# A change to a kernel

A Trainium2 kernel in raw Bass. Each change is traced through the code before it is run; then its result is given, and at the end why.

## The inputs

From the reference program:

~~~python
D_MODEL = 1024
BATCH = 1
SEQ = 1024
DEPTH = 2
CHUNK = 64
HEAD_DIM = 64
GROUP_WIDTH = D_MODEL // 4
N_HEADS = GROUP_WIDTH // HEAD_DIM
ROPE_THETA = 10000.0
NEG_INF = -1e30
A_PREV_CHUNKS = 8
REL_CLIP = 128
MLA_NOPE_DIM = HEAD_DIM
MLA_ROPE_DIM = HEAD_DIM // 2
MLA_V_DIM = HEAD_DIM
MLA_Q_RANK = 192
MLA_KV_RANK = 128
Q_BLOCK = 128
SWA_WINDOW = 128
SWA_PREV_CHUNKS = SWA_WINDOW // CHUNK
SWA_KV_HEADS = 2
MEM_LEN = 256
MEM_HEADS = 4
SPLIT_WIDTHS = (
    GROUP_WIDTH, GROUP_WIDTH, GROUP_WIDTH, GROUP_WIDTH,
    MLA_Q_RANK, MLA_KV_RANK, MLA_ROPE_DIM, GROUP_WIDTH,
    GROUP_WIDTH, SWA_KV_HEADS * HEAD_DIM, SWA_KV_HEADS * HEAD_DIM, GROUP_WIDTH,
    GROUP_WIDTH, GROUP_WIDTH,
)
PROJ_WIDTH = sum(SPLIT_WIDTHS)
DEPTH_2 = 1
GRID_W = 64
N_HEADS_2 = 16
HEAD_DIM_2 = D_MODEL // N_HEADS_2
ATTN_WIDTH = N_HEADS_2 * HEAD_DIM_2
WIN_ROWS = 8
WIN_COLS = 16
Q_COLS = 16
K_COLS = 32
N_CBLK = GRID_W // Q_COLS
LRU_WIDTH = D_MODEL
LRU_BLOCKS = 16
LRU_C = 8.0
def setup_inputs(seed=0):
    out = dict(first_inputs(seed))
    for name, value in second_inputs(seed + 1).items():
        if name != "x":
            out[name + "_2"] = value
    return out
def setup_inputs(seed=0):
    import zlib
    import numpy as np
    out = dict(_drawn_inputs(seed))
    spreads = {}
    factors = {'mem': 2.896,
     'rel_bias': 7.273,
     'mla_q_norm': 8.0,
     'w_uq': 3.219,
     'mla_kv_norm': 8.0,
     'swa_sinks': 8.0,
     'w_mem_kv': 2.833,
     'norm_ffn1_2': 6.227,
     'norm_mix_2': 6.011,
     'lru_b_gates_2': 4.571,
     'q_norm_2': 8.0,
     'k_norm_2': 8.0,
     'rel_pos_bias_2': 27.309,
     'norm_ffn2_2': 25.14,
     'conv_b_2': 5.188}
    for name, (base, spread) in spreads.items():
        noise = np.random.default_rng([zlib.crc32(name.encode()), seed]).standard_normal(out[name].shape)
        drawn = base * np.exp(spread * noise) if base else spread * noise
        out[name] = __import__('jax').numpy.asarray(drawn.astype(out[name].dtype))
    for name, factor in factors.items():
        out[name] = (out[name] * factor).astype(out[name].dtype)
    return out
~~~

## The kernel

This version passes the check below. Parts that the changes do not touch are left out, as marked.

~~~python
from contextlib import ExitStack
import numpy as np
import concourse.bass as bass
from concourse import mybir
F32 = mybir.dt.float32
I32 = mybir.dt.int32
HI = mybir.dt.float16
LO = mybir.dt.bfloat16
HI_MAX = 65504.0
ACT = mybir.ActivationFunctionType
ALU = mybir.AluOpType
AX = mybir.AxisListType
P = 128
D = 1024
T = 1024
KT = D // P
TT = T // P
HALF = 512
# ... lines 19 to 25 left out
FT = D_FF // P
# ... lines 27 to 29 left out
PLAIN_F = 4
BLOCKS = FT - PLAIN_F
# ... lines 32 to 61 left out
NS_COLS = 26
# ... lines 63 to 226 left out
    for turn in range(-1, MIX_TURNS):
# ... lines 228 to 272 left out
def tiles_before(section, turn, t):
    base, per = TILE_BASE[section]
    return turn * per[t % 4] + (base[t % 4] + t // 4)
# ... lines 276 to 281 left out
def build(nc, io):
    ctx = ExitStack()
    with ctx:
# ... lines 285 to 288 left out
        XT = sb("residual", [P, KT * T])
        XP = sb("operand", [P, 2, KT * T], HI)
        RAW = sb("panel_raw", [P, 2, 1024])
        WP = sb("panel_parts", [P, 2, 2, 1024], HI)
        STAT = sb("stats", [P, 2 * T])
# ... lines 294 to 296 left out
        LC = sb("layer_cols", [P, LAYERS, NL_COLS])
        SC = sb("second_cols", [P, NS_COLS])
# ... lines 299 to 302 left out
        NM = sb("neg_max", [P, 8])
# ... lines 304 to 314 left out
        def parts(start, cols):
            v = arena(start, cols)
            return v.bitcast(HI)[:, 0:cols], v.bitcast(LO)[:, cols:2 * cols]
# ... lines 318 to 339 left out
        MEMP = (R1[2].bitcast(HI), GATES[7].bitcast(LO))
        BQ, BK = [XT[:, n * T:(n + 1) * T] for n in range(4)], [XT[:, n * T:(n + 1) * T] for n in range(4, 8)]
# ... lines 342 to 345 left out
        XH, XL = XP[:, 0], XP[:, 1].bitcast(LO)
        AP_ = parts(0, FT * T)
        SIL = [arena(22528 + 1024 * s, 1024) for s in range(2)]
        AF = [arena(24576 + 1024 * s, 1024) for s in range(2)]
        SQ = [arena(26624 + 1024 * s, 1024) for s in range(2)]
        GAINED, SQSUM, ROOT = [SIL[1], AF[1]], STAT[:, 0:T], STAT[:, T:2 * T]
# ... lines 352 to 362 stand in the diff
            return v.bitcast(HI)[:, 0:HALF], v.bitcast(LO)[:, HALF:2 * HALF]
        WSLOT = [slot_parts(EX[:, 2048 + HALF * n:2048 + HALF * (n + 1)]) for n in range(5)] + \
            [(WP[:, n // 2, n % 2, 0:HALF], WP[:, n // 2, n % 2, HALF:1024].bitcast(LO)) for n in range(4)] + \
            [slot_parts(XT[:, HALF * n:HALF * (n + 1)]) for n in range(4)]
        NSLOTS = len(WSLOT)
        S_EARLY, S_LATE = arena(16384, 3 * HALF), XT[:, 2048:2048 + 3 * HALF]
        S1C = [XT[:, 3584 + HALF * n:3584 + HALF * (n + 1)] for n in range(2)]
        U2, U3, FACT = XT[:, 4608:5120], XT[:, 5120:5632], XT[:, 5632:6656]
        SILH = [XT[:, 6656:7168], XT[:, 7168:7680]]
        DOWN_HOME = [(EXR[:, 1024 * n:1024 * (n + 1)].bitcast(HI)[:, 0:1024], EXR[:, 1024 * n:1024 * (n + 1)].bitcast(LO)[:, 1024:2048]) for n in range(2)]
        HOME = {"av0": parts(12288, 1024), "mq0": parts(5120, 1024)}
# ... lines 374 to 410 left out
        tile_ready = [sem(f"tile_ready{s}") for s in range(4)]
        tile_taken = [sem(f"tile_taken{s}") for s in range(4)]
# ... lines 413 to 435 left out
        x_split = sem("x_split")
# ... lines 437 to 464 left out
        ffn_spilled = sem("ffn_spilled")
# ... lines 466 to 470 left out
        product_done = sem("product_done")
        first_kept = sem("first_product_kept")
        evicted = sem("block_evicted")
        half_silu = sem("half_silu")
        normed = sem("operand_normed")
        term_hi = sem("term_hi")
        term_clipped = sem("term_clipped")
        term_ready = sem("term_ready")
        term_ready_pool = sem("term_ready_pool")
# ... lines 480 to 522 left out
        def tview(base, k):
            return base[:, k * T:(k + 1) * T]
# ... lines 525 to 596 left out
        def block_of(idx, b):
            return (idx - 1) * BLOCKS + b
        def raw_block(b):
            v = EXR.rearrange("p (j c) -> p j c", j=2) if b % 2 == 0 else RAW
            return v[:, 0, 0:HALF], v[:, 0, HALF:1024], v[:, 1, 0:HALF], v[:, 1, HALF:1024]
        def sums_of(b):
            v = S_EARLY if PLAIN_F + b < 9 else S_LATE
            return v[:, 0:HALF], v[:, HALF:2 * HALF], v[:, 2 * HALF:3 * HALF]
        def weight_source(b, i):
# ... lines 606 to 611 stand in the diff
        def _(sp):
            def panel(section, turn, n, src, cols=1024):
                s = panel_slot(section, n)
                sp.wait_ge(panel_split[s], panels_before(section, turn, n) + 1)
                sp.dma_start(RAW[:, s, 0:cols], src).then_inc(panel_loaded[s], 16)
            def constants():
                for dst, name in ((ident, "ident"), (RC, "rope_cols"), (ones, "ones"), (SC, "scols"),
# ... lines 619 to 647 left out
            def residual_back(l, tiles):
                for k in tiles:
                    src = io["xT"][:, k, :] if l == 0 else spill[k]
                    sp.dma_start(tview(XT, k), src).then_inc(x_back[k], 16)
            for l in range(LAYERS):
# ... lines 653 to 659 left out
                else:
# ... lines 661 to 666 left out
                    for k in range(KT):
                        sp.wait_ge(affine_done, (l - 1) * KT + k + 2)
                        sp.dma_start(spill[k], tview(XT, k)).then_inc(layer_spilled, 16)
# ... lines 670 to 689 left out
            def ffn(idx):
# ... lines 691 to 693 left out
                for b in range(BLOCKS):
# ... lines 695 to 697 left out
                    elif b == 1:
                        for j in (2, 3):
                            sp.wait_ge(panel_split[panel_slot(f"gu{idx}", j)], panels_before(f"gu{idx}", PLAIN_F // 2 - 1, j) + 2)
                    else:
                        sp.wait_ge(weight_lo, 7 * block_of(idx, b - 1))
# ... lines 703 to 705 left out
                sp.wait_ge(weight_lo, 7 * BLOCKS * idx)
                for i in range(2):
                    for j in range(12):
                        c = FF_GROUPS[j % 3][1] * P
                        panel(f"down{idx}", i, j, io[f"wdn{idx}"][i, j][:, 0:c], c)
                        if (i, j) == (0, 3):
                            sp.wait_ge(act_split, FT * idx)
                            for k in range(KT):
                                sp.dma_start(tview(XT, k), spill[k]).then_inc(x_loaded[k], 16)
# ... lines 715 to 727 left out
            sp.wait_ge(tile_taken[3], tiles_before("down1", 2, 3))
# ... lines 729 to 731 left out
            sp.wait_ge(x_split, 8 * LAYERS + 16)
            bias(0)
            for j in range(MIX_TURNS):
# ... lines 735 to 738 left out
                else:
# ... lines 740 to 742 left out
                    for k in (0, 1, 2, 4, 5, 6, 7):
                        sp.dma_start(tview(XT, k), spill[k]).then_inc(x_loaded[k], 16)
# ... lines 745 to 747 left out
            with sp.Fori(0, 2) as i:
                for j in range(4):
                    sp.wait_ge(tile_taken[j], tiles_before("down2", i, j) + 1)
                    sp.dma_start(io["out"][i, j], XT[:, bass.ds((i * 4 + j) * T, T)]).then_inc(stored, 16)
            sp.wait_ge(stored, 16 * 8)
        @block.gpsimd
        def _(pool):
            steps = [0]
            def chained(ins):
                steps[0] += 1
                ins.then_inc(pool_step, 1)
                pool.wait_ge(pool_step, steps[0])
# ... lines 760 to 763 left out
            def panel(section, turn, n, cols, used, home=None, halves=False):
                s = panel_slot(section, n)
                hi, lo = home or (WP[:, s, 0], WP[:, s, 1].bitcast(LO))
# ... lines 767 to 771 left out
                if halves:
                    chained(nc.gpsimd.tensor_scalar(hi[:, 0:HALF], RAW[:, s, 0:HALF], HI_MAX, -HI_MAX, ALU.min, ALU.max))
                    nc.gpsimd.tensor_tensor(lo[:, 0:HALF], RAW[:, s, 0:HALF], hi[:, 0:HALF], ALU.subtract).then_inc(first_half_split, 1)
                c = slice(first, cols)
                chained(nc.gpsimd.tensor_scalar(hi[:, c], RAW[:, s, c], HI_MAX, -HI_MAX, ALU.min, ALU.max))
                nc.gpsimd.tensor_tensor(lo[:, c], RAW[:, s, c], hi[:, c], ALU.subtract).then_inc(panel_split[s], 1)
# ... lines 778 to 800 left out
            def scale(n, group):
# ... lines 802 to 844 left out
            def ffn(idx):
# ... lines 846 to 849 left out
                panel(f"gu{idx}", 0, 3, 1024, tile_done(f"gu{idx}", 0, 1))
                for i in range(1, PLAIN_F // 2):
                    restart()
                    for j in range(4):
                        if j >= 2:
                            used = tile_done(f"gu{idx}", i, j - 2)
                        else:
                            used = turn_before(f"gu{idx}", i, j + 2)
                        panel(f"gu{idx}", i, j, 1024, used)
                def weight_rest(b, i):
                    n = 7 * block_of(idx, b) + i
# ... lines 861 to 876 stand in the diff
                for i in range(2):
                    restart()
                    for j in range(12):
                        o = j - 2
                        before = 8 * i + ((idx - 1) * 16 + 1)
                        if o < 0 and i == 0:
                            pool.wait_ge(weight_lo, 7 * block_of(idx, BLOCKS))
# ... lines 884 to 918 left out
            def scale(n):
# ... lines 920 to 949 left out
        def _(pe):
            opened(pe, [*tile_ready, down_used])
            def acquire(section, turn, t):
                pe.wait_ge(tile_taken[t % 4], tiles_before(section, turn, t))
# ... lines 954 to 958 left out
            def product(out, stat, mov, first, last, skip=False):
                nc.tensor.matmul(out, stat[0], mov[0], start=first, stop=False, skip_group_check=skip)
                nc.tensor.matmul(out, stat[0], mov[1], start=False, stop=False, skip_group_check=skip)
                return nc.tensor.matmul(out, stat[1], mov[0], start=False, stop=last, skip_group_check=skip)
            def pick(pair, rows, cols):
                return pair[0][rows, cols], pair[1][rows, cols]
            ALL = slice(0, P)
# ... lines 966 to 979 left out
            def layer_piece(name, l, c):
# ... lines 981 to 996 left out
                if name[0] == "u":
# ... lines 998 to 1009 left out
                    if name[1] == "k":
                        product(dst, pick(w, ALL, slice(n * P, (n + 1) * P)), pick(KVN, ALL, cc), True, True).then_inc(done, 1)
# ... lines 1012 to 1093 left out
            def slot_scores_of(n, g):
# ... lines 1095 to 1113 left out
                if s.branch == "a":
                    q, kk = [q_of(s, u) for u in s.units], [k_of(s, u) for u in s.units]
                    s0, s1 = [score_cols(s, u) for u in s.units]
# ... lines 1117 to 1163 left out
            for l in range(LAYERS):
# ... lines 1165 to 1203 left out
                plain(dst, ones, XSUM).then_inc(tile_ready[3], 1)
                pe.wait_ge(slot_gated, (l + 1) * NSLOT)
                var = acquire("ln", l, layer_t["var"])
                for n in range(8):
# ... lines 1208 to 1216 left out
                    m.then_inc(tile_ready[t % 4], 1)
# ... lines 1218 to 1222 left out
                m.then_inc(tile_ready[2], 1)
            X0 = 8 * LAYERS
            def ffn(idx, xbase, before=None):
                def gu(i, j, home=None):
                    dst = acquire(f"gu{idx}", i, j)
                    w = weights(f"gu{idx}", i, j)
                    w = home or w
# ... lines 1230 to 1236 stand in the diff
                for k in range(KT):
                    if before and k + 2 < KT:
                        before(k + 2)
                    pe.wait_ge(x_split, xbase + k + 1)
# ... lines 1241 to 1247 stand in the diff
                dst = acquire(f"rms{idx}", 0, 3)
                pe.wait_ge(square_added, 7 * idx)
                plain(dst, ones, SQSUM).then_inc(tile_ready[3], 1)
                gu(0, 3)
                for i in range(1, PLAIN_F // 2):
                    for j in range(4):
                        gu(i, j)
                def block(b):
                    n = block_of(idx, b)
                    banks = block_banks(b)
# ... lines 1258 to 1288 stand in the diff
                    block(b)
                for i in range(2):
                    for j in range(4):
# ... lines 1292 to 1302 stand in the diff
                                w = DOWN_HOME[g]
                            pe.wait_ge(act_split, FT * (idx - 1) + k0 + nk)
                            for c in (0, HALF):
                                for k in range(nk):
                                    m = product(dst[:, c:c + HALF], pick(w, ALL, slice(k * P, (k + 1) * P)),
                                                pick(AP_, ALL, slice((k0 + k) * T + c, (k0 + k) * T + c + HALF)),
                                                g == 0 and k == 0, g == 2 and k == nk - 1)
                            m.then_inc(tile_ready[j] if g == 2 else down_used, 1)
# ... lines 1311 to 1391 left out
            pe.wait_ge(tile_taken[0], tiles_before("down1", 2, 0))
            wq = mix_weights("q", 0)
            for k in range(KT):
                pe.wait_ge(x_split, X0 + 8 + k + 1)
# ... lines 1396 to 1401 left out
            plain(dst, ones, STAT[:, 0:T]).then_inc(tile_ready[2], 1)
# ... lines 1403 to 1445 left out
        def _(act):
            steps = [0]
            def chained(ins):
                steps[0] += 1
                ins.then_inc(act_step, 1)
                act.wait_ge(act_step, steps[0])
# ... lines 1452 to 1459 left out
            def copy(dst, src, scale=1.0):
                return nc.scalar.activation(dst, src, ACT.Copy, scale=scale)
# ... lines 1462 to 1475 left out
            def keep_layer(at):
                for piece in LPIECE_ENDS.get(at, ()):
# ... lines 1478 to 1481 left out
                    if name == "av0" and c == 0:
                        act.wait_ge(first_key_ready, l + 1)
                        copy(AK[0], SCO[:, 0:T]).then_inc(first_key_kept, 1)
# ... lines 1485 to 1487 left out
                    if name[1] == "g":
# ... lines 1489 to 1493 left out
                        nc.scalar.activation(g, src, ACT.Tanh, scale=0.5).then_inc(gate_tanh, 1)
# ... lines 1495 to 1509 left out
                    elif name[:2] in ("bq", "bk"):
                        if name == "bq0" and c == 0:
                            act.wait_ge(x_split, 8 * (l + 1))
# ... lines 1513 to 1550 left out
            def slot_keep(n, g):
                _, s = SLOTS[n]
                for b, c0, blocks in s.chunks[g]:
                    if b == 0:
# ... lines 1555 to 1558 left out
                        copy(PTL[g][:, c0:c0 + w], TRB[0][:, 0:w]).then_inc(slot_kept[0], 1)
            def tables(n):
# ... lines 1561 to 1565 left out
                nc.scalar.activation(sin, sin, ACT.Sin, scale=RC[:, 4 + n:5 + n]).then_inc(rope_tab, 1)
            for l in range(LAYERS):
# ... lines 1568 to 1600 left out
                for k in range(KT):
                    t = layer_t[f"o{k}"]
                    act.wait_ge(tile_taken[t % 4], tiles_before("ln", l, t) + 1)
                    if k >= 4:
                        act.wait_ge(squares_summed, l * 4 + max(1, k - 4))
                    nc.scalar.activation(GATES[k % 4], tview(XT, k), ACT.Square).then_inc(sq_ready, 1)
# ... lines 1607 to 1610 left out
                nc.scalar.activation(LNY[:, 0:HALF], spread[:, 0:HALF], ACT.Abs_reciprocal_sqrt, scale=1.0 / D, bias=ln_eps)\
                  .then_inc(guess, 1)
                for k in range(KT):
                    act.wait_ge(scaled, l * 8 + k + 1)
                    nc.scalar.activation(tview(XT, k), tview(XT, k), ACT.Identity,
                                         scale=LC[:, l, k:k + 1], bias=LC[:, l, 8 + k:9 + k]).then_inc(affine_done, 1)
                    if l == LAYERS - 1:
                        act.wait_ge(affine_done, l * 8 + k + 2)
                        gained_square(0, k)
            def square(x, k, parity):
# ... lines 1621 to 1626 stand in the diff
                    act.wait_ge(tile_taken[2 * j], tiles_before(f"gu{idx}", i, 2 * j) + 1)
                    nc.scalar.activation(SILP[j], AFP[j], ACT.Silu).then_inc(silu_made[j], 1)
                def weight_part(b, i):
                    n = block_of(idx, b)
                    q = 7 * b + i
                    if i == 0:
                        act.wait_ge(raw_loaded[b % 2], 16 * ((BLOCKS - b % 2 + 1) // 2 * (idx - 1) + b // 2 + 1))
                    if i in (1, 3, 5):
                        act.wait_ge(sum_made, 4 * n + {1: 2, 3: 3, 5: 4}[i])
                    if q >= NSLOTS:
                        act.wait_ge(product_done, 7 * block_of(idx, 0) + q - NSLOTS + 1)
                    elif 5 <= q < 9:
# ... lines 1639 to 1681 stand in the diff
                        for i in range(5):
                            weight_part(b + 1, i)
                    gate_silu(b, 0)
                    if b + 1 < BLOCKS:
                        for i in range(5, 7):
                            weight_part(b + 1, i)
# ... lines 1688 to 1695 left out
            for k in range(KT):
                i, j = divmod(k, 4)
                act.wait_ge(tile_taken[j], tiles_before("down1", i, j) + 1)
                nc.scalar.dma_start(spill[k], tview(XT, k)).then_inc(spilled, 16)
                gain(1, k)
                square(tview(XT, k), k, k % 2)
            def keep(at):
                for piece in PIECE_ENDS.get(at, ()):
# ... lines 1704 to 1707 left out
                    if name == "gb":
                        g = GB[i % 2][:, cc]
                        piece_kept(act, name, i, (c,))
                        nc.scalar.activation(g, g, ACT.Tanh, scale=0.5).then_inc(gate_b_made, 1)
# ... lines 1712 to 1717 left out
                    if name == "ga":
                        piece_kept(act, name, i, (c,))
                        nc.scalar.activation(SGA[c], SGA[c], ACT.Tanh, scale=0.5).then_inc(gate_a_made, 1)
# ... lines 1721 to 1746 left out
            def decays(d, j):
# ... lines 1748 to 1752 left out
                nc.scalar.activation(r, r, ACT.Tanh, scale=DECA[:, j, 2 + d:3 + d]).then_inc(lru_a, 1)
# ... lines 1754 to 1763 left out
            def keep_turned(n, h):
# ... lines 1765 to 1768 left out
                copy(PTM[h][:, 0:nk], TRB[h][:, 0:nk]).then_inc(mix_kept, 1)
            act.wait_ge(first_mix_query, 1)
            act.wait_ge(spilled, 16 * KT)
            copy(QM[0], SCO[:, 0:T]).then_inc(first_mix_query_kept, 1)
# ... lines 1773 to 1789 left out
            for j in range(MIX_TURNS):
                more, last = j + 1 < MIX_TURNS, j == MIX_TURNS - 1
                for p in range(TT):
                    n = j * TT + p
                    for part in range(4):
# ... lines 1795 to 1804 left out
                        if (p, part) == (2, 2) and last:
                            act.wait_ge(y_ready, j)
                            nc.scalar.dma_start(tview(XT, 3), spill[3]).then_inc(x_loaded[3], 16)
# ... lines 1808 to 1828 left out
        def _(dve):
            steps = [0]
            V_ = nc.vector
            def chained(ins):
                steps[0] += 1
                ins.then_inc(dve_step, 1)
                dve.wait_ge(dve_step, steps[0])
# ... lines 1836 to 1838 left out
            def tt(out, a, b, op):
                return V_.tensor_tensor(out, a, b, op)
            def stt(out, a, s, b, op0, op1):
                return V_.scalar_tensor_tensor(out=out, in0=a, scalar=s, in1=b, op0=op0, op1=op1)
# ... lines 1843 to 1845 left out
            def split(hi, lo, src, done):
                chained(V_.tensor_scalar(hi, src, HI_MAX, -HI_MAX, ALU.min, ALU.max))
                tt(lo, src, hi, ALU.subtract).then_inc(done, 1)
# ... lines 1849 to 1854 left out
            def variance(v, section, turn, t, n, eps):
                V_.tensor_scalar(v, ready(section, turn, t)[:, :], 1.0 / n, eps, ALU.mult, ALU.add)\
                  .then_inc(tile_taken[t % 4], 1)
# ... lines 1858 to 1862 left out
            def split_operand(k, tile, cols=slice(0, T)):
                hi, lo = operand(k)
                split(hi[:, cols], lo[:, cols], tile[:, cols], op_split)
            def slot_row_max(n, g):
# ... lines 1867 to 1871 left out
                for u in units:
                    b = 4 * (n % 2) + u.i
                    dve.sem_inc(dve_waited, 1)
                    m = V_.tensor_tensor_reduce(out=probs_of(n, s, u), in0=score_cols(s, u), in1=bias_of(s, u),
                                                scale=-1.0, scalar=3e38, op0=ALU.add, op1=ALU.min, accum_out=NM[:, b:b + 1])
                    if s.branch != "c":
                        m.then_inc(slot_max, 1)
                if s.branch == "c":
# ... lines 1880 to 1884 left out
                    tt(ES[:, 0:4], nm, negsink[:, s.pair], ALU.subtract).then_inc(slot_max, 1)
# ... lines 1886 to 1923 left out
            def keep_layer(at):
                for piece in LPIECE_ENDS.get(at, ()):
                    name, l, c = piece
                    cc = slice(c * HALF, (c + 1) * HALF)
                    if name[0] == "o":
# ... lines 1929 to 1933 left out
                        stt(x, x, ALPHA, src, ALU.mult, ALU.add).then_inc(free, 1)
# ... lines 1935 to 1950 left out
                    elif name[1] == "g":
# ... lines 1952 to 1955 left out
                        stt(g, g, 1.0, src, ALU.add, ALU.mult).then_inc(free, 1)
            def normalise(l, step):
# ... lines 1958 to 1968 left out
                elif step == 6:
                    dve.wait_ge(cols_loaded, 16 * LAYERS)
                    stt(BRAW[0], BRAW[0], LC[:, l, 16:17], BINV[0], ALU.mult, ALU.mult).then_inc(b_normed, 1)
                elif step == 7:
                    stt(BRAW[1][0:64], BRAW[1][0:64], LC[0:64, l, 17:18], BINV[0][0:64], ALU.mult, ALU.mult).then_inc(b_normed, 1)
                elif step == 8:
                    stt(BRAW[2], BRAW[2], LC[:, l, 18:19], BINV[1], ALU.mult, ALU.mult).then_inc(b_normed, 1)
# ... lines 1976 to 1978 left out
                elif step == 10:
                    V_.tensor_scalar(QN[0][0:64, T:2 * T], BRAW[1][0:64], HI_MAX, -HI_MAX, ALU.min, ALU.max).then_inc(b_normed_hi, 1)
                elif step == 11:
                    tt(QN[1][:, 0:T], BRAW[0], QN[0][:, 0:T], ALU.subtract)
                elif step == 12:
                    dve.wait_ge(b_normed_hi, l + 1)
                    tt(QN[1][0:64, T:2 * T], BRAW[1][0:64], QN[0][0:64, T:2 * T], ALU.subtract).then_inc(q_split, 1)
                elif step == 13:
                    chained(V_.tensor_scalar(KVN[0], BRAW[2], HI_MAX, -HI_MAX, ALU.min, ALU.max))
                elif step == 14:
                    tt(KVN[1], BRAW[2], KVN[0], ALU.subtract).then_inc(kv_split, 1)
            def split_gained(n, k):
                dve.wait_ge(gained, 8 * n + k + 1)
# ... lines 1992 to 1998 stand in the diff
                dve.wait_ge(squares_summed, l * 4 + k)
            def add_squares(idx):
                for k in range(1, KT):
                    dve.wait_ge(square_made, 8 * (idx - 1) + k + 1)
                    tt(SQSUM, SQT[0] if k == 1 else SQSUM, SQT[k], ALU.add).then_inc(square_added, 1)
# ... lines 2004 to 2096 left out
            for l in range(LAYERS):
# ... lines 2098 to 2156 left out
                def centre(k):
# ... lines 2158 to 2161 left out
                    else:
                        m.then_inc(tile_taken[3], 1)
                        dve.wait_ge(tile_taken[3], tiles_before("ln", l, 3) + 1)
                centre(0)
                for k in range(KT):
# ... lines 2167 to 2170 left out
                    tt(x, x, ready("ln", l, t), ALU.add).then_inc(tile_taken[t % 4], 1)
# ... lines 2172 to 2180 left out
                dve.sem_inc(tile_taken[t % 4], 1)
                refine(LNV, LNY, LNT, l * 3 + 3)
                for k in range(KT + 2):
                    if k < KT:
                        tt(tview(XT, k), tview(XT, k), LNY, ALU.mult).then_inc(scaled, 1)
# ... lines 2186 to 2196 left out
            def ffn(idx):
                add_squares(idx)
                variance(SILP[0], f"rms{idx}", 0, 3, D, 1e-6)
                refine(SILP[0], ROOT, AFP[0], 3 * LAYERS + 1 + (17 if idx == 2 else 0) + (idx == 2))
                restart()
                def plain_pair(f):
                    i, j = divmod(f, 2)
                    g = ready(f"gu{idx}", i, 2 * j)
                    tt(AFP[j], g[:, :], ROOT, ALU.mult).then_inc(tile_taken[2 * j], 1)
                    u = ready(f"gu{idx}", i, 2 * j + 1)
                    dve.wait_ge(silu_made[j], i + (PLAIN_F // 2 * (idx - 1) + 1))
                    tt(AFP[j], u[:, :], SILP[j], ALU.mult).then_inc(tile_taken[2 * j + 1], 1)
                    dve.wait_ge(tile_taken[2 * j + 1], tiles_before(f"gu{idx}", i, 2 * j + 1) + 1)
# ... lines 2210 to 2231 stand in the diff
                    g = block_of(idx, b)
                    if n == 0:
                        dve.wait_ge(raw_loaded[b % 2], 16 * ((BLOCKS - b % 2 + 1) // 2 * (idx - 1) + b // 2 + 1))
                        if b > 0:
                            dve.wait_ge(weight_lo, 7 * (g - 1) + 6)
                    out, x, y, op = ((s1, a21, a22, ALU.add), (s2, s1, a11, ALU.subtract), (a21, a11, a21, ALU.subtract),
                                     (s4, a12, s2, ALU.subtract))[n]
                    tt(out, x, y, op).then_inc(sum_made, 1)
                    if n in (0, 1):
                        dve.wait_ge(sum_made, 4 * g + n + 1)
                def weight_clip(b, i):
                    hi = WSLOT[(7 * b + i) % NSLOTS][0]
# ... lines 2244 to 2308 stand in the diff
                        keep_block(b - 1)
                    if more:
                        for n in range(4):
                            weight_sum(b + 1, n)
                    evict(b, 0)
                    if more:
                        weight_clip(b + 1, 0)
                        weight_clip(b + 1, 1)
                        weight_clip(b + 1, 2)
                    evict(b, 1)
                    evict(b, 2)
# ... lines 2320 to 2326 stand in the diff
                keep_block(BLOCKS - 1)
                if idx == 1:
                    restart()
                    chained(V_.memset(STAT[:, 0:T], 0.0))
                    for k in range(KT):
                        i, j = divmod(k, 4)
                        x = tview(XT, k)
                        dve.wait_ge(x_loaded[k], 32)
                        stt(x, ready("down1", i, j)[:, :], 0.5, x, ALU.mult, ALU.add).then_inc(tile_taken[j], 1)
                        split_gained(1, k)
                        add_square(k, k % 2)
                else:
                    for i in range(2):
                        for j in range(4):
                            x = tview(XT, 4 * i + j)
                            dve.wait_ge(x_loaded[4 * i + j], 64)
                            stt(x, ready("down2", i, j)[:, :], 0.5, x, ALU.mult, ALU.add).then_inc(tile_taken[j], 1)
            ffn(1)
            V_.tensor_scalar(in_order(XC), by_eighth(ready("rmsm", 0, 2)), 1.0 / D, 1e-6, ALU.mult, ALU.add)\
              .then_inc(tile_taken[2], 1)
            dve.wait_ge(tile_taken[2], tiles_before("rmsm", 0, 2) + 1)
# ... lines 2348 to 2352 left out
            stt(MROOT, TMP_M, 1.5, MROOT, ALU.add, ALU.mult).then_inc(mix_root_ready, 1)
# ... lines 2354 to 2366 left out
            def mix_variance(piece):
# ... lines 2368 to 2370 left out
                stt(NT[:, cc], src, 1.0 / HD, MEPS[:, cc], ALU.mult, ALU.add).then_inc(free, 1)
            def mix_refine(n, i, step):
# ... lines 2373 to 2380 left out
                else:
                    x = (QM, KM)[n][i % 2]
                    stt(x, x, SC[:, 24 + n:25 + n], y, ALU.mult, ALU.mult).then_inc(qk_normed, 1)
# ... lines 2384 to 2393 left out
            def conv_parts(i, part):
# ... lines 2395 to 2397 left out
                else:
                    tt(XCP[1], XC, XCP[0], ALU.subtract).then_inc(conv_split, 1)
            def merge_gates(i):
                for c in range(2):
# ... lines 2402 to 2404 left out
                    stt(g, SGA[c].rearrange("p (r q) -> p r q", r=ROWS), 1.0, g, ALU.add, ALU.mult).then_inc(gate_merged, 1)
            def lru(d, i, step):
# ... lines 2407 to 2416 left out
                elif step == 2:
                    stt(TMP_M, TMP_M, 1.0, r, ALU.add, ALU.mult).then_inc(lru_u, 1)
# ... lines 2419 to 2424 left out
            def combine(i, step):
# ... lines 2426 to 2429 left out
                elif step == 1:
                    dve.wait_ge(gate_merged, 2 * i + 2)
                    stt(RF, RF, 0.5, GR, ALU.mult, ALU.mult).then_inc(gate_used, 1)
# ... lines 2433 to 2439 left out
                else:
                    tt(YP[1][:, yc], RF, YP[0][:, yc], ALU.subtract).then_inc(y_split, 1)
            def row_max(n):
# ... lines 2443 to 2446 left out
                for h in range(2):
                    b = 2 * (n % 2) + h
                    dve.sem_inc(dve_waited, 1)
                    V_.tensor_tensor_reduce(out=mix_probs_at(n, h), in0=mix_scores_at(n, h), in1=mix_bias(j, p, h),
                                            scale=-1.0, scalar=3e38, op0=ALU.add, op1=ALU.min,
# ... lines 2452 to 2622 left out
def ffn_panels(w_gu, w_down):
    g, u = panels_of(w_gu[:, :D_FF]), panels_of(w_gu[:, D_FF:])
    gu = np.stack([g, u], axis=1).reshape(FT // 2, 4, P, 1024)
# ... lines 2626 to 2684 left out
    for idx in (1, 2):
# ... lines 2686 to 2705 left out
~~~

## The check

Each version is built for the chip and then run in the instruction-level simulator with its race detector on. The run must end, and the outputs must be finite and agree with the reference within bounds. A version can fail by a data race, a semaphore race, a deadlock, NaN or inf, wrong values, a read of memory that it has not written, or a refusal by the build. The simulator fills memory that was never written with NaN and refuses most reads of bytes that still belong to an earlier tile. The race detector takes semaphore waits and drains, with what follows from them, as order. Queue order serves between TensorE's matmuls and transposes, except in the row-tile case below; on another engine it does not order a compute instruction's write after an earlier compute instruction's read, whatever the distance. It also counts as data races, when nothing orders them, two engines on one PSUM bank and 32-partition quadrant, reads included; two matmuls from different row tiles of one tiling mode into one bank and quadrant; and two Pool instructions in which different Q7 cores both read or both write the same 16 partitions, the cores being counted from each operand's start partition. A wait on an engine's compute instruction covers its earlier compute instructions. Most reads of SBUF or PSUM bytes last written under another tensor's name are refused, padding included.

## Change 1, to the kernel above

~~~diff
--- before.py
+++ after.py
@@ -352,11 +352,14 @@
         EX = sb("ffn_extra", [P, 4608])
         EXR = EX[:, 0:2048]
         SQT = [arena(c, 1024) for c in (11264, 12288, 26624, 27648, 22528, 24576)] + [EXR[:, 0:1024], EXR[:, 1024:2048]]
-        PLAIN = [parts(c, 1024) for c in (8192, 9216, 10240, 13312, 14336, 15360, 19968, 20992)]
         SILP, AFP = [arena(2048 + 1024 * s, 1024) for s in range(2)], [arena(4096 + 1024 * s, 1024) for s in range(2)]
         XPF = XP.rearrange("p a c -> p (a c)")
-        TCH = [XPF[:, 4096 * c:4096 * c + 2048] for c in range(4)] + [parts(22528 + 2048 * c, 2048)[0] for c in range(3)]
-        TCL = [XPF[:, 4096 * c + 2048:4096 * c + 4096].bitcast(LO) for c in range(4)] + [parts(22528 + 2048 * c, 2048)[1] for c in range(3)]
+        HOMES = [(XPF[:, 4096 * c:4096 * c + 2048], XPF[:, 4096 * c + 2048:4096 * c + 4096].bitcast(LO)) for c in range(4)]
+        B11, B12, B21, B22 = HOMES
+        B_T1, B_T2, B_T3 = [parts(22528 + 2048 * c, 2048) for c in range(3)]
+        B_T4 = B12
+        OPERANDS = [B11, B_T2, B_T1, B_T3, B21, B22, B_T4]
+        XPQ = XP.rearrange("p a c -> p (a c)").rearrange("p (q s c) -> p q s c", q=4, s=2)
         X4 = XT.rearrange("p (k t) -> p k t", k=KT)
         Q11, Q12, Q21, Q22 = (X4[:, k:k + 4, c:c + HALF] for k in (0, 4) for c in (0, HALF))
         def slot_parts(v):
@@ -606,6 +609,9 @@
             a11, a12, s3, a22 = raw_block(b)
             s1, s2, s4 = sums_of(b)
             return (a11, s2, s1, s3, a12, s4, a22)[i]
+        def operand_at(k, c):
+            home, t = HOMES[2 * (k // 4) + c // HALF], slice(k % 4 * HALF, (k % 4 + 1) * HALF)
+            return home[0][:, t], home[1][:, t]
         def block_banks(b):
             return [PS[:, 2048 * (b % 2) + HALF * n:2048 * (b % 2) + HALF * (n + 1)] for n in range(4)]
         @block.sync
@@ -861,16 +867,14 @@
                     hi, lo = WSLOT[(7 * b + i) % NSLOTS]
                     pool.wait_ge(weight_clipped, n + 1)
                     nc.gpsimd.tensor_tensor(lo, weight_source(b, i), hi, ALU.subtract).then_inc(weight_lo, 1)
-                def term_rest(c, q, n):
+                def term_rest(home, q, n):
+                    hi, lo = [v.rearrange("p (k t) -> p k t", k=4) for v in home]
                     pool.wait_ge(term_clipped, 2 * (idx - 1) + n + 1)
-                    nc.gpsimd.tensor_tensor(TCL[c].rearrange("p (k t) -> p k t", k=4), q,
-                                            TCH[c].rearrange("p (k t) -> p k t", k=4), ALU.subtract).then_inc(term_ready_pool, 1)
-                for i in range(5):
+                    nc.gpsimd.tensor_tensor(lo, q, hi, ALU.subtract).then_inc(term_ready_pool, 1)
+                term_rest(B_T2, Q22, 0)
+                for i in range(7):
                     weight_rest(0, i)
-                term_rest(1, Q22, 0)
-                term_rest(2, Q11, 1)
-                for i in range(5, 7):
-                    weight_rest(0, i)
+                term_rest(B_T4, Q21, 1)
                 for b in range(1, BLOCKS):
                     for i in range(7):
                         weight_rest(b, i)
@@ -1230,7 +1234,7 @@
                     for c in (0, HALF):
                         for k in range(KT):
                             m = product(dst[:, c:c + HALF], pick(w, ALL, slice(k * P, (k + 1) * P)),
-                                        pick(PLAIN[k], ALL, slice(c, c + HALF)), k == 0, k == KT - 1)
+                                        operand_at(k, c), k == 0, k == KT - 1)
                     m.then_inc(tile_ready[j], 1)
                 dsts = [acquire(f"gu{idx}", 0, j) for j in range(2)]
                 ws = [weights(f"gu{idx}", 0, j) for j in range(2)]
@@ -1241,7 +1245,7 @@
                     for j in range(2):
                         for c in (0, HALF):
                             m = product(dsts[j][:, c:c + HALF], pick(ws[j], ALL, slice(k * P, (k + 1) * P)),
-                                        pick(PLAIN[k], ALL, slice(c, c + HALF)), k == 0, k == KT - 1)
+                                        operand_at(k, c), k == 0, k == KT - 1)
                         if k == KT - 1:
                             m.then_inc(tile_ready[j], 1)
                 gu(0, 2, THIRD_FFN[idx])
@@ -1258,31 +1262,27 @@
                     turn = PLAIN_F // 2
                     for i, (bank, first) in enumerate(((0, True), (1, True), (2, True), (1, False), (0, False), (2, False), (1, False))):
                         pe.wait_ge(weight_lo, 7 * n + i + 1)
-                        if b == 0:
-                            if i in (1, 2):
-                                pe.wait_ge(term_ready_pool, 2 * (idx - 1) + i)
-                            else:
-                                pe.wait_ge(term_ready, 5 * (idx - 1) + {0: 1, 3: 3, 4: 4, 5: 4, 6: 5}[i])
-                        if i < 3:
-                            if b < 2:
-                                for j in (2 * b, 2 * b + 1):
-                                    pe.wait_ge(tile_taken[j], tiles_before(f"gu{idx}", turn, j))
-                            elif i == 1:
-                                pe.wait_ge(evicted, 7 * (n - 2) + 7)
-                            else:
-                                pe.wait_ge(half_silu, 2 * (n - 2) + (1 if i == 0 else 2))
+                        if b == 0 and i in (1, 6):
+                            pe.wait_ge(term_ready_pool, 2 * (idx - 1) + (1 if i == 1 else 2))
+                        if b == 0 and i in (2, 3):
+                            pe.wait_ge(term_ready, 2 * (idx - 1) + i - 1)
+                        if i < 3 and b < 2:
+                            for j in (2 * b, 2 * b + 1):
+                                pe.wait_ge(tile_taken[j], tiles_before(f"gu{idx}", turn, j))
+                        elif i < 3:
+                            pe.wait_ge(evicted, 9 * (n - 2) + (4, 8, 6)[i])
                         if i == 3:
-                            pe.wait_ge(evicted, 7 * n + 1)
+                            pe.wait_ge(evicted, 9 * n + 1)
                         if i == 4:
                             pe.wait_ge(first_kept, n + 1)
                         if i == 5:
-                            pe.wait_ge(evicted, 7 * n + 3)
+                            pe.wait_ge(evicted, 9 * n + 3)
                         if i == 6:
-                            pe.wait_ge(evicted, 7 * n + 2)
+                            pe.wait_ge(evicted, 9 * n + 2)
                         hi, lo = WSLOT[(7 * b + i) % NSLOTS]
                         for k in range(4):
                             w, t = slice(k * P, (k + 1) * P), slice(k * HALF, (k + 1) * HALF)
-                            m = product(banks[bank], (hi[:, w], lo[:, w]), (TCH[i][:, t], TCL[i][:, t]),
+                            m = product(banks[bank], (hi[:, w], lo[:, w]), (OPERANDS[i][0][:, t], OPERANDS[i][1][:, t]),
                                         first and k == 0, k == 3, True)
                         m.then_inc(product_done, 1)
                 for b in range(BLOCKS):
@@ -1292,11 +1292,9 @@
                         dst = acquire(f"down{idx}", i, j)
                         if i == 0:
                             if j == 0:
-                                pe.wait_ge(evicted, 7 * block_of(idx, BLOCKS - 1))
-                                pe.wait_ge(half_silu, 2 * block_of(idx, BLOCKS - 1))
+                                pe.wait_ge(evicted, 9 * block_of(idx, BLOCKS - 1))
                             if j == 2:
-                                pe.wait_ge(evicted, 7 * block_of(idx, BLOCKS))
-                                pe.wait_ge(half_silu, 2 * block_of(idx, BLOCKS))
+                                pe.wait_ge(evicted, 9 * block_of(idx, BLOCKS))
                         for g, (k0, nk) in enumerate(FF_GROUPS):
                             w = weights(f"down{idx}", i, 3 * j + g)
                             if (i, j) == (0, 0) and g < 2:
@@ -1621,6 +1619,10 @@
                 act.wait_ge(sq_used, k + (U0 - 1))
                 nc.scalar.activation(SQ[parity], x, ACT.Square).then_inc(sq_ready, 1)
             def ffn(idx):
+                act.wait_ge(ffn_spilled, 16 * KT * idx)
+                for k in range(KT):
+                    nc.scalar.activation(tview(XT, k), tview(XT, k), ACT.Copy,
+                                         scale=SC[:, 16 * (idx - 1) + k:16 * (idx - 1) + k + 1]).then_inc(normed, 1)
                 inverse_root(SILP[0], ROOT, f"rms{idx}", 0, 3)
                 def plain_silu(f):
                     i, j = divmod(f, 2)
@@ -1639,43 +1641,36 @@
                         j = 2 if panel_slot(f"gu{idx}", 2) == (q - 5) // 2 else 3
                         act.wait_ge(tile_ready[j], tiles_before(f"gu{idx}", PLAIN_F // 2, j))
                     elif q >= 9:
-                        act.wait_ge(term_ready, 5 * idx)
+                        act.wait_ge(term_ready, 2 * idx)
                         act.wait_ge(term_ready_pool, 2 * idx)
                     copy(WSLOT[q % NSLOTS][0], weight_source(b, i)).then_inc(weight_hi, 1)
-                def term_part(c, q, n):
+                def term_part(home, q, n):
                     act.wait_ge(normed, 12 * (idx - 1) + n)
-                    copy(TCH[c].rearrange("p (k t) -> p k t", k=4), q).then_inc(term_hi, 1)
+                    copy(home[0].rearrange("p (k t) -> p k t", k=4), q).then_inc(term_hi, 1)
                 def first_copy(b):
                     n = block_of(idx, b)
                     act.wait_ge(product_done, 7 * n + 1)
                     if b == 0:
-                        act.wait_ge(term_ready, 5 * idx)
+                        act.wait_ge(term_ready, 2 * idx)
                         act.wait_ge(term_ready_pool, 2 * idx)
                     if b >= 2:
-                        act.wait_ge(evicted, 7 * (n - 2) + 5)
+                        act.wait_ge(evicted, 9 * (n - 2) + 7)
                     copy(S1C[b % 2], block_banks(b)[0]).then_inc(first_kept, 1)
                 def gate_silu(b, h):
-                    n = block_of(idx, b)
-                    if h == 0:
-                        act.wait_ge(product_done, 7 * n + 5)
-                        if b > 0:
-                            act.wait_ge(evicted, 7 * n)
-                    else:
-                        act.wait_ge(evicted, 7 * n + 4)
-                    nc.scalar.activation(SILH[h], block_banks(b)[0 if h == 0 else 2], ACT.Silu).then_inc(half_silu, 1)
+                    act.wait_ge(evicted, 9 * block_of(idx, b) + (4 if h == 0 else 6))
+                    nc.scalar.activation(SILH[h], SILH[h], ACT.Silu).then_inc(half_silu, 1)
                 plain_silu(0)
-                for i in range(5):
+                weight_part(0, 0)
+                for home, q, n in ((B_T1, Q11, 9), (B_T3, Q12, 10), (B_T2, Q22, 11)):
+                    term_part(home, q, n)
+                plain_silu(1)
+                for i in range(1, 5):
                     weight_part(0, i)
-                plain_silu(1)
-                for c, q, n in ((0, Q11, 8), (5, Q22, 8), (1, Q22, 11), (2, Q11, 9), (3, Q12, 10), (4, Q21, 8)):
-                    term_part(c, q, n)
-                if PLAIN_F > 2:
-                    plain_silu(2)
-                term_part(6, Q21, 12)
-                if PLAIN_F > 2:
-                    plain_silu(3)
+                for f in range(2, PLAIN_F):
+                    plain_silu(f)
                 for i in range(5, 7):
                     weight_part(0, i)
+                term_part(B_T4, Q21, 12)
                 for b in range(BLOCKS):
                     first_copy(b)
                     if b + 1 < BLOCKS:
@@ -1992,7 +1987,9 @@
                 if n == 1:
                     split_x_by_eighth(k, GAINED[k % 2])
                 else:
-                    split(PLAIN[k][0], PLAIN[k][1], GAINED[k % 2], x_split)
+                    a, c = k // 4 * 2, k % 4 * HALF
+                    hi, lo = (XPQ[:, a:a + 2, s_, c:c + HALF] for s_ in range(2))
+                    split(hi, lo.bitcast(LO), GAINED[k % 2].rearrange("p (a c) -> p a c", a=2), x_split)
             def sum_square(l, k):
                 dve.wait_ge(sq_ready, l * 8 + k + 1)
                 tt(SUM5, GATES[0] if k == 1 else SUM5, GATES[k % 4], ALU.add).then_inc(squares_summed, 1)
@@ -2210,22 +2207,16 @@
                     chained(tt(AFP[j], AFP[j], ROOT, ALU.mult))
                     t = slice(f * T, (f + 1) * T)
                     split(AP_[0][:, t], AP_[1][:, t], AFP[j], act_split)
-                def norm_operand():
-                    dve.wait_ge(ffn_spilled, 16 * KT * idx)
-                    for k in range(KT):
-                        stt(tview(XT, k), tview(XT, k), SC[:, 16 * (idx - 1) + k:16 * (idx - 1) + k + 1], ROOT, ALU.mult, ALU.mult)\
-                          .then_inc(normed, 1)
-                    dve.wait_ge(normed, 12 * (idx - 1) + 8)
-                def term_sum(out, a, b, n):
+                def term_sum(out, a, b, n, after):
+                    dve.wait_ge(normed, 12 * (idx - 1) + after)
                     tt(out, a, b, ALU.subtract).then_inc(normed, 1)
-                    dve.wait_ge(normed, 12 * (idx - 1) + n)
-                def term_clip(c, n):
-                    dve.wait_ge(term_hi, 7 * (idx - 1) + n)
-                    return V_.tensor_scalar(TCH[c], TCH[c], HI_MAX, -HI_MAX, ALU.min, ALU.max)
-                def term_split(c, q, n):
-                    chained(term_clip(c, n))
-                    tt(TCL[c].rearrange("p (k t) -> p k t", k=4), q, TCH[c].rearrange("p (k t) -> p k t", k=4), ALU.subtract)\
-                      .then_inc(term_ready, 1)
+                def term_clip(home, n):
+                    dve.wait_ge(term_hi, 4 * (idx - 1) + n)
+                    return V_.tensor_scalar(home[0], home[0], HI_MAX, -HI_MAX, ALU.min, ALU.max)
+                def term_split(home, q, n):
+                    hi, lo = [v.rearrange("p (k t) -> p k t", k=4) for v in home]
+                    chained(term_clip(home, n))
+                    tt(lo, q, hi, ALU.subtract).then_inc(term_ready, 1)
                 def weight_sum(b, n):
                     a11, a12, a21, a22 = raw_block(b)
                     s1, s2, s4 = sums_of(b)
@@ -2244,65 +2235,65 @@
                     dve.wait_ge(weight_hi, 7 * block_of(idx, b) + i + 1)
                     V_.tensor_scalar(hi, hi, HI_MAX, -HI_MAX, ALU.min, ALU.max).then_inc(weight_clipped, 1)
                 def evict(b, step):
-                    n = 7 * block_of(idx, b)
+                    g = block_of(idx, b)
+                    n = 9 * g
                     b1, b2, b3, b4 = block_banks(b)
                     s1 = S1C[b % 2]
                     if step == 0:
-                        dve.wait_ge(first_kept, block_of(idx, b) + 1)
-                        dve.wait_ge(product_done, n + 2)
+                        dve.wait_ge(first_kept, g + 1)
+                        dve.wait_ge(product_done, 7 * g + 2)
                         m = tt(U2, b2, s1, ALU.add)
                     elif step == 1:
-                        dve.wait_ge(product_done, n + 4)
+                        dve.wait_ge(product_done, 7 * g + 4)
                         m = tt(U3, b2, s1, ALU.add)
                     elif step == 2:
                         dve.wait_ge(evicted, n + 2)
                         m = tt(b4, b3, U3, ALU.add)
                     elif step == 3:
-                        dve.wait_ge(product_done, n + 6)
+                        dve.wait_ge(product_done, 7 * g + 5)
+                        m = tt(SILH[0], b1, ROOT[:, 0:HALF], ALU.mult)
+                    elif step == 4:
+                        dve.wait_ge(product_done, 7 * g + 6)
                         m = tt(b3, b3, U2, ALU.add)
-                    elif step == 4:
-                        dve.wait_ge(product_done, n + 7)
-                        m = tt(b2, b2, s1, ALU.add)
                     elif step == 5:
                         dve.wait_ge(evicted, n + 5)
-                        dve.wait_ge(half_silu, 2 * block_of(idx, b) + 1)
+                        m = tt(SILH[1], b3, ROOT[:, HALF:T], ALU.mult)
+                    elif step == 6:
+                        dve.wait_ge(product_done, 7 * g + 7)
+                        m = tt(b2, b2, s1, ALU.add)
+                    elif step == 7:
+                        dve.wait_ge(evicted, n + 7)
+                        dve.wait_ge(half_silu, 2 * g + 1)
                         m = tt(FACT[:, 0:HALF], b2, SILH[0], ALU.mult)
                     else:
-                        dve.wait_ge(half_silu, 2 * block_of(idx, b) + 2)
+                        dve.wait_ge(half_silu, 2 * g + 2)
                         m = tt(FACT[:, HALF:T], b4, SILH[1], ALU.mult)
                     m.then_inc(evicted, 1)
                 def keep_block(b):
-                    for step in (4, 5, 6):
+                    for step in (6, 7, 8):
                         evict(b, step)
-                    dve.wait_ge(evicted, 7 * block_of(idx, b) + 7)
+                    dve.wait_ge(evicted, 9 * block_of(idx, b) + 9)
+                    chained(tt(FACT, FACT, ROOT, ALU.mult))
                     t = slice((PLAIN_F + b) * T, (PLAIN_F + b + 1) * T)
                     split(AP_[0][:, t], AP_[1][:, t], FACT, act_split)
                 plain_pair(0)
-                norm_operand()
+                term_sum(Q11, Q12, Q11, 9, 8)
+                term_sum(Q12, Q22, Q12, 10, 9)
+                term_sum(Q22, Q22, Q11, 11, 10)
+                term_sum(Q21, Q21, Q22, 12, 11)
+                plain_pair(1)
                 for n in range(4):
                     weight_sum(0, n)
-                plain_pair(1)
+                term_split(B_T1, Q11, 1)
+                term_clip(B_T2, 3).then_inc(term_clipped, 1)
+                term_split(B_T3, Q12, 2)
                 for i in range(5):
                     weight_clip(0, i)
-                term_split(0, Q11, 1)
-                term_split(5, Q22, 2)
-                dve.wait_ge(term_ready, 5 * (idx - 1) + 2)
-                term_sum(Q11, Q12, Q11, 9)
-                term_sum(Q12, Q22, Q12, 10)
-                term_sum(Q22, Q22, Q11, 11)
-                term_clip(1, 3).then_inc(term_clipped, 1)
-                term_clip(2, 4).then_inc(term_clipped, 1)
-                if PLAIN_F > 2:
-                    plain_pair(2)
-                term_split(3, Q12, 5)
-                term_split(4, Q21, 6)
-                dve.wait_ge(term_ready, 5 * (idx - 1) + 4)
-                term_sum(Q21, Q21, Q22, 12)
-                term_split(6, Q21, 7)
-                if PLAIN_F > 2:
-                    plain_pair(3)
+                for f in range(2, PLAIN_F):
+                    plain_pair(f)
                 for i in range(5, 7):
                     weight_clip(0, i)
+                term_clip(B_T4, 4).then_inc(term_clipped, 1)
                 for b in range(BLOCKS):
                     more = b + 1 < BLOCKS
                     if b > 0:
@@ -2320,7 +2311,8 @@
                     if more:
                         weight_clip(b + 1, 3)
                         weight_clip(b + 1, 4)
-                    evict(b, 3)
+                    for step in (3, 4, 5):
+                        evict(b, step)
                     if more:
                         weight_clip(b + 1, 5)
                         weight_clip(b + 1, 6)
~~~

### Trace

1. Hunks in order.
- 352: `PLAIN` goes. `HOMES` cuts XP into four 4096-column quarters (2048 hi, 2048 lo). T1 to T3 lie at arena 22528 to 28672, and `B_T4 = B12`.
- 609: `operand_at` maps (k, c) to a home.
- 861: Pool splits T2 first and T4 last.
- 1230/1241: plain matmuls read the homes.
- 1258/1292: PE waits are renumbered, with `evicted` now 9 per block.
- 1621: ACT applies the gain in place on XT, incrementing `normed` 8 times.
- 1639: ACT's term and SiLU order changes.
- 1992: `split` writes into XP.
- 2210/2244/2320: DVE makes the sums on gained x. ROOT moves to eviction, with new steps 3 and 5 and a multiply of FACT.

2. Layout. `Q11, Q12, Q21, Q22` take k in (0,4), then c in (0,512). `operand_at(5, 512)` gives HOMES[3], columns 512:1024. The writer for k=5 uses a=2, c=512, so XPQ[:, 2:4, s, 512:1024], and its second half is quarter 3. These agree. Each quarter is 4096 wide, so XPQ with s=2, c=2048 fits 16384 columns. The `a=2` view of GAINED matches [P,2,512].

3. Algebra. Q11 becomes B12-B11 (T1), Q12 becomes B22-B12 (T3), Q22 becomes B22-T1 (T2), and Q21 becomes B21-T2 (T4). OPERANDS pairs a11·B11, s2·T2, s1·T1, s3·T3, a12·B21, s4·B22, a22·T4, as before. B21 and B22 are the splits of gained x made earlier, so the in-place sums do not disturb them. ROOT is per token, hence per column of each output half once the products are combined. Gate halves get it before SiLU and the up half gets it once through FACT. The values are right.

4. `normed`. ACT gives 1..8. DVE waits 8, then sums give 9..12, each waiting for its predecessor. ACT waits 9, 10, 11 and later 12. For idx=2 the base is 12, and ACT already waited for 12 in ffn(1). DVE increments only after ACT's eight, so no mixed count satisfies a wait early.

5. `term_hi`: ACT order T1, T3, T2, T4 gives 1, 2, 3, 4. DVE asks 1 for T1, 3 for T2, 2 for T3 and 4 for T4, which matches. `term_ready` totals 2 and the Pool counter totals 2. PE asks pool 1 for i=1, ready 1 and 2 for i=2 and 3, and pool 2 for i=6. B11 needs only the `x_split` waits already passed.

6. Evictions. Steps 0..5 run in the block, 6..8 in `keep_block`. Step 2 waits n+2, step 5 waits n+5, step 7 waits n+7. SiLU waits 9g+4 and 9g+6, just after steps 3 and 5. Bank reuse two blocks later: bank 0 last read by step 3 (4), bank 1 by step 7 (8), bank 2 by step 5 (6). `(4, 8, 6)[i]` names exactly these. ACT's first copy of bank 0 is covered since step 0 waited `first_kept`. Each DVE op has one PSUM input.

7. SILH overwrite. Does DVE step 3 of block b overwrite SILH[0] while it is being read? `keep_block(b-1)` waits evicted 9·block+9 first. On block 0, SILH overlays Q21/Q22, yet step 0 waited `first_kept`, which follows ACT's waits for both term counters. FACT's in-place multiply is chained before the split. Its next overwrite follows waits on later DVE `evicted` counts.

8. Deadlock trial. ACT: silu(0), weight 0, terms at 9, 10, 11, silu(1), weights 1..4. DVE: pair(0), sums, pair(1), weight sums, T1 split, T2 clip, T3 split, weight clips. Pool takes T2, then weights. Weight 0 needs no sum, and pair(0) needs silu(0), issued earlier. No cycle shows.

9. XT on ACT. The gain writes XT after `act.wait_ge(ffn_spilled, 16 * KT * idx)`. That closes the DMA reads. ACT's own square and gain also read XT, a WAR on one engine. Whether the spill's own wait covers them sits in omitted lines 1462-1475, so this stays open.

10. B12 reuse. T4 overwrites B12, which every plain product reads through `operand_at(k, HALF)` for k<4. The last plain product is gu(1,3). Which waits put ACT's hi write after it? `term_part(B_T4, Q21, 12)` has only `normed` ≥ 12, which DVE reaches before pair(1). Before it on ACT, `plain_silu(3)` is i=1, j=1 and waits `tile_taken[2]`. That proves gu(1,2) was read, not gu(1,3). Weight parts 5 and 6 are q=5,6, so `(q - 5) // 2` is 0. They wait `tile_ready[2]` if `panel_slot(gu, 2)` is 0, otherwise `tile_ready[3]`. `sum_made` 4 is also early.

11. So with panel 2 of gu in slot 0, ACT's latest PE fact is the end of gu(1,2). PE then runs gu(1,3), reading home 1 hi at XPF 4096:6144, while ACT writes 4096:6144. DVE's clip of T4 comes after `plain_pair(3)` has waited for gu(1,3), and Pool follows the clip, so only ACT's hi write is exposed. The old code put T4 in its own arena space, so it did not need this order.

12. Slot parity. `panel_slot` is omitted. Gu uses 4 panels a turn and down 12. PE's loading of panels 0 and 1, then panel 3 into panel 1's slot, shows alternation. Slot 0 for even panels is the natural case, but an offset would turn the wait into `tile_ready[3]` and close the race for that idx. The race needs slot 0 in either ffn.

13. Other moved writes. T1 is now written after silu(0), over GAINED and SQT bytes. `normed` 9 comes from DVE after its square sums and splits, which closes them. XT weight slots at q≥9 wait both term counters at 2·idx.

14. Weighing. Arithmetic, counts and banks hold. The riskiest access is ACT's hi copy into B12, with no printed wait on gu(1,3) unless the slot test selects tile 3. ACT's in-place gain is a second ordering doubt. The forecast is a data race on the B12 quarter of XP, with a pass possible if slot parity falls the other way.

Verdict before the run: it fails with a data race (chance of passing: 40 in 100).

### Result

The version failed with a data race.

~~~text
RaceCondition: Single-core race (core 0)
WRITE(operand) without proper synchronization with prior op READ(operand) which is PE instruction #6589, but this WRITE is only synchronized with PE instructions through #6562.
Prior Instruction I-11628 :  PE Matmult out=[dt.float32@pair_set+3584:[[4096, 128], [1, 512]]] in=[dt.float16@operand_set+4096:[[16384, 128], [1, 512]], dt.bfloat16@panel_parts_set+3072:[[4096, 128], [1, 128]]] start_tensor_calc=False stop_tensor_calc=False tile_size=(128, 128) tile_position=(0, 0) 
Current Instruction I-25758 : ACT Activation wait:S[operand_normed]>=12 out=[dt.float16@operand_set+4096:[[16384, 128], [1, 2048]]] in=[dt.float32@residual_set+4096:[[8192, 128], [1024, 4], [1, 512]], 0, 1, 0] func=ActivationFunctionType.Copy  update:S[term_hi]++1
~~~

## Trying a fix

Steps 10 and 11 found it: `wait:S[operand_normed]>=12` with `operand_set+4096` is ACT's T4 copy into `B12`, and PE #6589, writing `pair_set+3584`, is the second half of gu(1,3), beyond ACT's #6562. A repair can put that product before the copy; only this ACT write is uncovered.

~~~diff
--- before.py
+++ after.py
@@ -1671,4 +1671,5 @@
                 for i in range(5, 7):
                     weight_part(0, i)
+                act.wait_ge(tile_ready[3], tiles_before(f"gu{idx}", PLAIN_F // 2, 3))
                 term_part(B_T4, Q21, 12)
                 for b in range(BLOCKS):
~~~

The count is the one at which PE has finished gu(1,3), its last plain product, so every read of `B12` precedes the hi copy; the DVE clip and Pool subtraction follow the copy. PE needs nothing from T4 before gu(1,3), so no cycle arises, and later increments are also PE's. The remaining risk is a hidden fault, chiefly ACT's in-place gain on XT or the earlier writes into XP in the second FFN. A pass is more likely than not. Chance of passing: 74 in 100.

The patched version passed the check.

The run confirms that waiting for gu(1,3) closes the race, and the check finds no second fault behind it; the patched version was not run on a chip. The wait cures the fault and adds little order beyond what B12 needs: PE increments `tile_ready[3]` only at the end of gu(1,3), after the matmuls for k of 4 to 7, which read B22 in the second half. It gives up the overlap of ACT's T4 high copy with gu(1,3). Giving T4 space of its own, as before the change, would be another place to mend.

## Why change 1 failed

The deciding rule is in the message: a write must be synchronized with the earlier PE read of the same bytes. The Trainium skill's overview says that engines run in parallel and that unsynchronized access to one memory is a real hazard, so a chip could multiply by T4 values instead of B12. Before the change the plain products read `PLAIN`, and T4 had its own arena space.

The trace in hindsight. The trace's forecast was right, and steps 10 and 11 decided it. One detail of step 12 is wrong: the printed `panel(f"gu{idx}", 0, 3, 1024, tile_done(f"gu{idx}", 0, 1))` is Pool's split of panel 3, not a load by PE, though it does support the alternation of slots.

Steps 10 to 12 rested on the left-out `panel_slot`. The message settles it for the FFN in which the race was reported: tile 3's weights are read at `panel_parts` +3072, which is slot 1. Step 12's escape, where the wait becomes `tile_ready[3]`, does not hold there.

Step 9's doubt about ACT's in-place gain on XT rested on left-out lines. The patched version keeps that code unchanged and passed, so the check finds no race in it; the printed lines alone do not close it.

To carry over. When a buffer's later contents are moved into space that earlier matmuls still read, find the last matmul that reads it. Then check that the first write, here ACT's copy rather than DVE's later clip, is ordered after that matmul's completion, by a wait of its own or by what follows from other waits.
